# A change to a kernel

A Trainium2 kernel in raw Bass. Each change is traced through the code before it is run; then its result is given, and at the end why.

## The inputs

From the reference program:

~~~python
D_MODEL = 1024
BATCH = 1
SEQ = 256
DEPTH = 1
N_META = 16
BLK = 128
META_BLK = BLK
MLA_HEADS = 6
MLA_Q_RANK = 256
MLA_KV_RANK = 128
MLA_NOPE = 64
MLA_ROPE = 32
MLA_V = 64
ROPE_THETA = 10000.0
DIFF_HEADS = 4
DIFF_QK = 32
DIFF_V = 2 * DIFF_QK
SWA_HEADS = 6
SWA_KV_HEADS = 2
SWA_HD = 64
WINDOW = 128
REL_BUCKETS = 32
REL_MAX_DIST = 128
N_BIAS_HEADS = DIFF_HEADS + SWA_HEADS
D_FF = -(-(8 * D_MODEL) // (3 * 256)) * 256
NEG_INF = -1e30
IN_WIDTHS = (MLA_Q_RANK, MLA_KV_RANK, MLA_ROPE,
             DIFF_HEADS * 2 * DIFF_QK, DIFF_HEADS * 2 * DIFF_QK, DIFF_HEADS * DIFF_V,
             SWA_HEADS * SWA_HD, SWA_KV_HEADS * SWA_HD, SWA_KV_HEADS * SWA_HD)
D_IN = sum(IN_WIDTHS)
IN_OFFSETS = tuple(sum(IN_WIDTHS[:i + 1]) for i in range(len(IN_WIDTHS) - 1))
D_MIX = MLA_HEADS * MLA_V + DIFF_HEADS * DIFF_V + SWA_HEADS * SWA_HD
DN_HEADS = 8
DN_HEAD_DIM = 128
DN_W = DN_HEADS * DN_HEAD_DIM
DN_CONV = 4
DN_CHUNK = 64
NSA_HEADS = 16
NSA_GROUPS = 4
def setup_inputs(seed=0):
    out = dict(first_inputs(seed))
    for name, value in second_inputs(seed + 1).items():
        if name != "x":
            out[name + "_2"] = value
    return out
def setup_inputs(seed=0):
    import zlib
    import numpy as np
    out = dict(_drawn_inputs(seed))
    spreads = {}
    factors = {'attn_norm': 3.239,
     'mla_q_norm': 8.0,
     'mla_kv_norm': 8.0,
     'diff_lambda': 4.817,
     'diff_subln': 5.139,
     'swa_sinks': 22.869,
     'ffn_norm': 3.308,
     'norm_mix_2': 4.436,
     'dn_out_norm_2': 8.0,
     'nsa_q_norm_2': 8.0,
     'nsa_k_norm_cmp_2': 200.0,
     'nsa_k_norm_slc_2': 81.737,
     'nsa_k_norm_win_2': 92.607,
     'cmp_pos_k_2': 8.0,
     'cmp_pos_v_2': 29.24,
     'norm_mlp_2': 12.533}
    for name, (base, spread) in spreads.items():
        noise = np.random.default_rng([zlib.crc32(name.encode()), seed]).standard_normal(out[name].shape)
        drawn = base * np.exp(spread * noise) if base else spread * noise
        out[name] = __import__('jax').numpy.asarray(drawn.astype(out[name].dtype))
    for name, factor in factors.items():
        out[name] = (out[name] * factor).astype(out[name].dtype)
    return out
~~~

## The kernel

This version passes the check below. Parts that the changes do not touch are left out, as marked.

~~~python
import math
from contextlib import ExitStack
import numpy as np
import concourse.bass as bass
from concourse import mybir
F32 = mybir.dt.float32
I32 = mybir.dt.int32
F32R = mybir.dt.float32r
ALU = mybir.AluOpType
ACT = mybir.ActivationFunctionType
AXX = mybir.AxisListType.X
P = 128
D = 1024
KD = D // P
SEQ = 256
TT = SEQ // P
META = 16
ALL = META + SEQ
EPS = 1e-6
NEG = -1e30
MH, MQR, MKR, NOPE, ROPE, MV = 6, 256, 128, 64, 32, 64
DH, DQK, DV = 4, 32, 64
SH, SG, SD, WIN = 6, 2, 64, 128
BUCKETS, BH = 32, 10
FF1 = 2816
FT1 = FF1 // P
# ... lines 27 to 30 left out
NH2, GH = 8, 4
NSH, NSG, ND = 16, 4, 64
CL, CS, NC = 32, 16, 15
# ... lines 34 to 36 left out
HB = P // 2
PIECE = 1024
RAW, SPLIT = 5, 6
AHEAD = 4
# ... lines 41 to 45 left out
    for name, width in names:
# ... lines 47 to 61 left out
WIDTHS = {}
def _pieces(name, count, width=PIECE):
    for n in range(count):
        WIDTHS[f"{name}.{n}"] = width
FEATURES1 = ["cq0", "cq1", "ckv", "dq0", "dq1", "dk0", "dk1", "sq0", "sq1", "sq2", "sk", "kr"]
for _n in FEATURES1[:7]:
    WIDTHS["in1_" + _n] = PIECE
_pieces("in1t", 4, 2 * 384)
for _n in FEATURES1[7:]:
# ... lines 71 to 73 left out
for _js in OUT_PARTS:
    for _n in range(2):
        for _j in _js:
# ... lines 77 to 90 stand in the diff
    else:
        _pieces(_n, 4)
for _n in range(8):
    for _f in range(4 * _n, 4 * _n + 4):
        WIDTHS[f"up2.{_f}"] = PIECE
    if _n >= 1:
        for _f in range(4 * _n - 4, 4 * _n):
            WIDTHS[f"down2.{_f}"] = PIECE
for _f in range(28, 32):
    WIDTHS[f"down2.{_f}"] = PIECE
PIECES = list(WIDTHS)
WHOLE = {n for n in PIECES if n.split(".")[0] in ("mla", "cmp")}
BY_POOL = {n for n in PIECES if "." in n and n.split(".")[0] in ("dv1", "dq0", "dq1", "z0", "z1")}
INDEX = {n: i for i, n in enumerate(PIECES)}
# ... lines 105 to 107 left out
STARTS = {}
_at = 0
for _n, _w in WIDTHS.items():
# ... lines 111 to 113 left out
def build(nc, consts, params, weights, x, meta, out, line_dram):
    ctx = ExitStack()
    with ctx:
# ... lines 117 to 119 left out
        def sem(name):
            if name not in sems:
                sems[name] = ctx.enter_context(nc.semaphore(name))
            return sems[name]
        psum = ctx.enter_context(nc.psum_tensor("psum", [P, 8, 512], F32))
# ... lines 125 to 128 left out
        X = sb("X", [P, TT, D])
        hT = sb("hT", [P, 2, KD, ALL], F32R)
        ones = sb("ones", [P, P])
        st = sb("st", [P, 192])
        ARENA = 25472
        with nc.sbuf_tensor("arena", [P, ARENA], F32) as arena:
# ... lines 135 to 145 left out
        def par(name, rows=P):
            a, w = PARAM[name]
            return pbuf[0:rows, a:a + w]
        ident = cbuf[:, 0:P]
# ... lines 150 to 159 left out
        KM = 4 * ALL
# ... lines 161 to 166 left out
        att1 = lay(end, [("S", 2 * KM), ("PTm", 2 * 512), ("final", D), ("held", 3 * ALL)])
# ... lines 168 to 170 left out
        aT = both(8192, FT1, SEQ)
        two = lay(0, [("Xn", TT * D)])
# ... lines 173 to 191 left out
        junk3 = [arena[:, at:at + TT * D].rearrange("p (t n) -> p t n", t=TT) for at in (4096, end)]
# ... lines 193 to 197 left out
        turn = [0, 8]
        def bank_of(name):
# ... lines 200 to 213 stand in the diff
            ins.then_inc(bank_free[jobs[name][0]], 1)
        counts = {}
        def signal(ins, name, by=1):
            ins.then_inc(sem(name), by)
            counts[name] = counts.get(name, 0) + by
            return counts[name]
        piece_used = {}
        def used_up(eng, name):
            after = piece_used[name]
            if isinstance(after, tuple):
                eng.wait_ge(sem(after[0]), after[1])
            else:
                b, n = jobs[after]
                eng.wait_ge(bank_full[b], n + 1)
        def loaded(eng, name):
            i = INDEX[name]
            eng.wait_ge(sem(f"piece_in{i % RAW}"), 16 * (i // RAW + 1))
# ... lines 231 to 252 left out
                    got.append(dict(kind="cmp", qt=qt, hs=hs, keys=NC, meta=NC, tiles=0, name=f"cmp{qt}_{g}"))
# ... lines 254 to 280 left out
        def backwards(ps):
            src = ps[:, 0:SEQ]
# ... lines 283 to 328 left out
        def slabs(g):
            own, width = (att1, ALL) if g["kind"] in ("mla", "dif", "swa") else (nsa, SEQ)
            par_ = g["i"] % 2
            if own is nsa:
                at = (0, 4 * SEQ, nsa_third)[g["i"] % 3]
                S = arena[:, nsa_S + at:nsa_S + at + 4 * SEQ].rearrange("p (m n) -> p m n", m=4)
            else:
                S = own["S"].rearrange("p (b m n) -> p b m n", b=2, m=4)[:, par_]
# ... lines 337 to 339 left out
        sig = sb("sig", [P, 112])
        soft = sb("soft", [P, 56])
        gl = sb("gl", [P, TT, NH2])
        gcb = sb("gcb", [P, 64])
        hid = sb("hid", [P, 2, 60])
        kcT = sb("kcT", [P, 2, WIDE])
        VC = sb("VC", [P, 2, 256])
# ... lines 347 to 350 left out
        scr = sb("scr", [P, 514])
# ... lines 352 to 360 left out
        def last_turn(g):
            per = 512 // (P * g["tiles"]) if g["tiles"] else 0
            return f"tt_{g['name']}_{(len(g['hs']) - 1) // per}" if per else f"tm_{g['name']}"
        block = ctx.enter_context(nc.Block())
        @block.tensor
# ... lines 366 to 371 stand in the diff
                    turn[0] += 1
                if used[bank]:
                    pe.wait_ge(bank_free[bank], used[bank])
                jobs[name] = (bank, used[bank])
                used[bank] += 1
                return psum[:, bank, :]
# ... lines 378 to 383 stand in the diff
            def split(name):
                taken[0] = INDEX[name] + 1
                pe.wait_ge(sem("split_pool" if name in BY_POOL else "split_vector"), TURN[name])
                return split_slot(name)
# ... lines 388 to 394 left out
            arrivals = {}
# ... lines 396 to 410 left out
            def feature_product(name, cols, ps, acts=hT, ahead_of={}):
                w = [half.rearrange("p (k n) -> p k n", k=KD) for half in split(name)]
                for k in range(KD):
                    if k in ahead_of:
                        ahead_of[k]()
                    need(k)
# ... lines 417 to 423 stand in the diff
                    name = f"{unit}.{j}"
                    w = [half.rearrange("p (k n) -> p k n", k=2) for half in split(name)]
                    for job, cols in tiles:
                        for k in range(2):
                            need(2 * j + k)
                            last = three(bank_of(job)[:, 0:width], [acts[:, s, 2 * j + k, cols] for s in range(2)],
# ... lines 430 to 435 stand in the diff
                        done_with(name, last)
                    if j == 2 and amid:
                        amid()
            def scores(g):
                for n, (h, c) in enumerate(g["maps"]):
                    name, at, first, end = score_job(g, n)
# ... lines 442 to 447 left out
            def turned(g):
# ... lines 449 to 465 left out
                per = 512 // (P * g["tiles"]) if g["tiles"] else 0
# ... lines 467 to 470 left out
                    for t in range(g["tiles"]):
                        at = P * ((n % per) * g["tiles"] + t)
# ... lines 473 to 482 left out
                if g["tiles"]:
                    per = 512 // (P * g["tiles"])
# ... lines 485 to 495 left out
                    for t in range(g["tiles"]):
                        at = P * (n * g["tiles"] + t)
                        flat = PT.rearrange("p m n -> p (m n)")
                        last = mm(o, flat[:, at:at + P], vt[t], start=(t == 0 and not g["meta"]),
                                  stop=(t == g["tiles"] - 1))
# ... lines 501 to 646 left out
            def norm_turn(tag, count, src):
                pe.wait_ge(sem(tag), count)
# ... lines 649 to 656 stand in the diff
                        job = f"{tag}_{t}_{nh}"
                        if f == 0:
                            opened(job, 4 + 2 * t + nh)
                        last = three(bank_of(job), [acts[:, s, f, tiles2[t]] for s in range(2)],
                                     [h[:, 512 * nh:512 * nh + 512] for h in w], f == 0, f == tiles - 1)
                        if f == tiles - 1:
                            closed(last, job)
                    return last
# ... lines 665 to 670 stand in the diff
                            if f == tiles - 1:
                                piece_used[f"{what}.{f}"] = f"{tag}_1_1"
# ... lines 673 to 678 stand in the diff
                    done_with(f"{what}.{f}", last)
            def inverse_rows():
                pe.wait_ge(sem("rms2"), 1)
                ps = opened("rows2")
                for t in range(TT):
                    last = mm(ps[:, P * t:P * t + P], st[:, 4 + t:5 + t].to_broadcast([P, P]), ident, start=True, stop=True)
                closed(last, "rows2")
# ... lines 686 to 692 stand in the diff
                done_with(f"gate.{f}", feature_product(f"gate.{f}", tok, ps[:, 0:SEQ],
                                                       ahead_of={4: lambda: first_rows(1)} if f == 0 else {}))
                if f == 0:
                    turn[0], turn[1] = 0, 4
                closed(feature_product(f"up1.{f}", tok, ps[:, SEQ:2 * SEQ]), name)
# ... lines 698 to 722 stand in the diff
                    piece = f"{uname}.{2 * n + j}"
                    last = feature_product(piece, tok, ps[:, SEQ * j:SEQ * j + SEQ])
# ... lines 725 to 728 left out
            def conv_half(which, place, first, n):
                feature_pair(f"d{which}{first // 4}", n, f"cv_{which}{first // 2 + n}")
# ... lines 731 to 734 left out
            ksw = nsa["ksw"].rearrange("p (t n) -> p t n", t=TT)
# ... lines 736 to 746 left out
            def compressed_keys_values():
                freed(pe, "hid")
                ps = opened("kvc2")
                for s in range(2):
                    for g in range(NSG):
                        slot = g if s else 2 * (g % 2) + g // 2
                        last = mm(ps[0:NC, 256 * s + 64 * slot:256 * s + 64 * slot + 64], hid[:, s, 15 * g:15 * g + 15],
                                  par("w2k" if s == 0 else "w2v"), start=True, stop=True)
                closed(last, "kvc2")
            def compressed_keys_turned():
                ps = opened("kcT")
                pe.wait_ge(sem("kc_norm"), 1)
# ... lines 759 to 761 left out
            def queries_turned():
                pe.wait_ge(sem("nq_norm"), 2)
                for k in range(KD):
                    name = f"nqT_{k}"
                    ps = opened(name)
                    for t in range(TT):
                        last = nc.tensor.transpose(ps[:, P * t:P * t + P], Q[:, t, P * k:P * k + P], ident)
                    closed(last, name)
            def keys_turned():
                pe.wait_ge(sem("nk_norm"), 2)
                for b in range(2):
                    name = f"nkT_{b}"
                    ps = opened(name)
                    for s in range(2):
                        for t in range(TT):
                            src = ksw[:, t, 256 * b + P * s:256 * b + P * s + P]
# ... lines 778 to 799 stand in the diff
            for k in range(KD):
                freed(pe, f"nqT_{k}")
# ... lines 802 to 806 left out
            def decay_sums():
                pe.wait_ge(sem("gates"), 1)
# ... lines 809 to 855 left out
            half = [slice(0, HB), slice(HB, P)]
# ... lines 857 to 963 left out
        def _(sp):
            for t in range(TT):
                sp.dma_start(X[:, t, :], x[P * t:P * t + P, :]).then_inc(sem(f"x{t}_in"), 16)
# ... lines 967 to 969 left out
            for i, name in enumerate(PIECES):
# ... lines 971 to 978 left out
                sp.dma_start(raw[:, i % RAW, 0:w], src).then_inc(sem(f"piece_in{i % RAW}"), 16)
            for t in range(TT):
                for nh in range(2):
                    freed(sp, f"d2_{t}_{nh}")
                sp.dma_start(out[P * t:P * t + P, :], X[:, t, :]).then_inc(sem("stored"), 16)
            sp.wait_ge(sem("stored"), 16 * TT)
        @block.scalar
        def _(act):
            A = nc.scalar.activation
            act.dma_start(cbuf[:, :], consts[:, 0:NCHELD]).then_inc(sem("const_in"), 16)
            act.dma_start(att1["held"], consts[:, NCHELD:NEARLY]).then_inc(sem("const_in"), 16)
            act.dma_start(att1["S"][:, 0:NLATE - NEARLY], consts[:, NEARLY:NLATE]).then_inc(sem("const_in"), 16)
            act.dma_start(pbuf[:, :], params[:, 0:NHELD]).then_inc(sem("const_in"), 16)
            act.dma_start(att1["final"], params[:, NHELD:NPARAM]).then_inc(sem("final_in"), 16)
            at = [0]
            def first_parts(n):
                for name in PIECES[at[0]:n]:
                    at[0] += 1
                    if name in WHOLE or name in BY_POOL:
                        continue
                    whole_piece = loaded(act, name)
                    slot_free(act, name)
                    signal(A(split_slot(name)[0], whole_piece, ACT.Copy), "first_parts")
            keep_ahead[act] = first_parts
            def square_sums(src, col, junk, rows=P):
                return A(junk, src, ACT.Square, accum_out=st[0:rows, col:col + 1])
            def turned_out(name_of, dst, width, gain=lambda k: None, parted=True, ks=range(KD)):
                for k in ks:
                    name = name_of(k)
                    full(act, name)
                    g = gain(k)
                    src = bank_of(name)[:, 0:width]
                    out_ = dst[:, 0, k, 0:width] if parted else dst[:, k, 0:width]
                    ins = A(out_, src, ACT.Copy) if g is None else A(out_, src, ACT.Copy, scale=g)
                    if parted:
                        signal(ins, "turned_first")
                    else:
                        release(ins, name)
# ... lines 1017 to 1048 left out
                if g["tiles"]:
                    per = 512 // (P * g["tiles"])
                    flat = PT.rearrange("p m n -> p (m n)")
                    for j in range((nm + per - 1) // per):
                        w = P * g["tiles"] * min(per, nm - per * j)
# ... lines 1054 to 1081 left out
            act.dma_start(line_dram, att1["PTm"][0:BH, 0:2 * LINE]).then_inc(sem("lines_out"), 16)
# ... lines 1083 to 1100 left out
            def queries(dst, what, c, scale):
                full(act, f"p1_{what}{c}")
                release(A(dst[:, c, :].rearrange("p (t n) -> p t n", t=TT), backwards(bank_of(f"p1_{what}{c}")), ACT.Copy,
                          scale=scale), f"p1_{what}{c}")
# ... lines 1105 to 1157 left out
            for f in range(FT1):
                full(act, f"gu_{f}")
                freed(act, f"gu_{f}")
# ... lines 1161 to 1191 stand in the diff
                act.wait_ge(sem("conv_raw"), 8 * w + h + 2)
                signal(A(cv[:, w, h:h + 2, :], cv[:, w, h:h + 2, :], ACT.Silu), "conv_done", 2)
            def z_out(n):
                Z = dn["Z"].rearrange("p (t n) -> p t n", t=TT)
                for t in range(TT):
# ... lines 1197 to 1211 stand in the diff
                      bank_of("kcT")[:, 0:32].rearrange("p (s n) -> p s n", s=2)[:, :, 0:NC], ACT.Copy, scale=par("k_cmp")), "kcT")
            for t in range(TT):
                full(act, f"nk_{t}")
                signal(A(nsa["Z"][:, 1024 + 512 * t:1536 + 512 * t], bank_of(f"nk_{t}"), ACT.Square), "k_squares")
# ... lines 1216 to 1242 left out
            for t in range(TT):
                for q in range(2):
# ... lines 1245 to 1247 left out
                    ins = A(sqb, bank_of(name), ACT.Square)
# ... lines 1249 to 1317 left out
            for j in range(FT2 // 2):
                name = f"up_{j}"
                full(act, name)
                if j >= 4:
                    act.wait_ge(sem("hidden2"), j - 3)
# ... lines 1323 to 1327 left out
        def _(pool):
            nc.gpsimd.memset(ones[:, :], 1.0).then_inc(sem("ones"), 1)
            nc.gpsimd.memset(att1["PTm"], 0.0).then_inc(sem("meta_zero"), 1)
# ... lines 1331 to 1349 left out
            def pool_parts(names):
                for name in names:
# ... lines 1352 to 1354 left out
                    nc.gpsimd.tensor_copy(first, whole_piece).then_inc(sem("pool_first"), 1)
# ... lines 1356 to 1376 left out
            for j in range(FT2 // 2):
# ... lines 1378 to 1381 left out
                nc.gpsimd.tensor_tensor(a2[:, 1, 2 * j:2 * j + 2, :], v, a2[:, 0, 2 * j:2 * j + 2, :].bitcast(F32), ALU.subtract)\
                    .then_inc(sem("hidden2"), 1)
        @block.vector
        def _(dve):
            V_ = nc.vector
            def link(ins):
                n = signal(ins, "vector_step")
                dve.wait_ge(sem("vector_step"), n)
            def step(ins):
                signal(ins, "vector_step")
            def settle():
                dve.wait_ge(sem("vector_step"), counts["vector_step"])
            at = [0]
            def second_parts(n):
                for name in PIECES[at[0]:n]:
# ... lines 1397 to 1400 left out
                    dve.wait_ge(sem("first_parts"), TURN[name])
# ... lines 1402 to 1404 left out
            def turned_rest(name_of, dst, width, gain=lambda k: None, ks=range(KD)):
                for k in ks:
                    name = name_of(k)
                    full(dve, name)
                    turned[0] += 1
                    dve.wait_ge(sem("turned_first"), turned[0])
                    first, second = dst[:, 0, k, 0:width].bitcast(F32), dst[:, 1, k, 0:width]
                    src = bank_of(name)[:, 0:width]
                    g = gain(k)
                    if g is None:
                        release(V_.tensor_tensor(second, src, first, ALU.subtract), name)
                    else:
                        release(V_.scalar_tensor_tensor(out=second, in0=src, scalar=g, in1=first,
                                                        op0=ALU.mult, op1=ALU.subtract), name)
            turned = [0]
            def inv_sqrt(y, v, a, b, tag=None):
                step(V_.tensor_scalar(y.bitcast(I32), v.bitcast(I32), -0.5, 1597463007.0, ALU.mult, ALU.add))
                link(V_.tensor_scalar(b, v, -0.5, None, ALU.mult))
                for _n in range(3):
                    newton(y, a, b, tag if _n == 2 else None)
# ... lines 1425 to 1442 left out
            def residual(names_, last=False):
                for t, nh, name in names_:
                    full(dve, name)
                    xs = X[:, t, 512 * nh:512 * nh + 512]
                    release(V_.tensor_tensor(xs, bank_of(name), xs, ALU.add), name)
                if not last:
                    for t, nh, name in names_:
                        freed(dve, name)
# ... lines 1451 to 1642 left out
                signal(V_.tensor_tensor(aT[:, 1, f, :], u, aT[:, 0, f, :].bitcast(F32), ALU.subtract), "hidden1")
            freed(dve, "rows2")
            for f in range(FT1):
                full(dve, f"gu_{f}")
                release(V_.tensor_tensor(ffn1["gu"].rearrange("p (s n) -> p s n", s=4)[:, f % 4, :], bank_of(f"gu_{f}"),
                                         ffn1["rows"], ALU.mult), f"gu_{f}")
# ... lines 1649 to 1671 stand in the diff
                for g in range(NSG):
                    r = 64 * (g % 2)
                    src = bank_of(name)[r:r + 64, SEQ * (g // 2):SEQ * (g // 2) + SEQ]
                    for odd in range(2):
                        o = 64 * odd
                        view = bass.AP(tensor=src.tensor, offset=src.offset + odd,
                                       ap=[src.ap[0], [2, 16], [CS, NC]])
                        pos = par("pos_k" if s_ == 0 else "pos_v")[o:o + 64, :]
                        ins = V_.tensor_tensor(blk[o:o + 64, s_, :, g, :], view, bc(pos, [64, 16, NC]), ALU.add)
                        if g == NSG - 1 and odd == 1:
# ... lines 1682 to 1700 stand in the diff
                name = f"cv_{which}{first // 2 + n}"
                full(dve, name)
                both = [(first + 2 * n + j, bank_of(name)[:, SEQ * j:SEQ * j + SEQ]) for j in range(2)]
                for h, raw in both:
                    step(V_.tensor_scalar(cv[:, w, h, :], raw, taps[:, 8 * w + h, 3:4], None, ALU.mult))
                settle()
                for back in (1, 2, 3):
                    for h, raw in both:
                        o = cv[:, w, h, back:SEQ]
                        ins = V_.scalar_tensor_tensor(out=o, in0=raw[:, 0:SEQ - back], scalar=taps[:, 8 * w + h, 3 - back:4 - back],
                                                      in1=o, op0=ALU.mult, op1=ALU.add)
                        if back < 3:
                            step(ins)
                        else:
                            signal(ins, "conv_raw")
                    if back < 3:
# ... lines 1717 to 1730 stand in the diff
            dve.wait_ge(sem("vc_zero"), 1)
            for n in range(4):
                a = 256 + 128 * (n % 2)
                ins = V_.tensor_copy(VC[32 * n:32 * n + NC, :, 64 * n:64 * n + 64],
# ... lines 1735 to 1737 left out
                else:
                    release(ins, "kvc2")
            link(V_.tensor_tensor(scr[0:NC, 0:256], kcn[0:NC, :], kcn[0:NC, :], ALU.mult))
            link(V_.tensor_reduce(st[0:NC, 64:68], scr[0:NC, 0:256].rearrange("p (h d) -> p h d", d=ND), AXX, ALU.add))
# ... lines 1742 to 1748 stand in the diff
                for t in range(TT):
                    freed(dve, f"nq{n}_{t}")
            dve.wait_ge(sem("q_squares"), 4)
            link(V_.tensor_reduce(st[:, 64:96], junk.rearrange("p (h d) -> p h d", d=ND), AXX, ALU.add))
            inv_rms(st[:, 96:128], st[:, 64:96], ND, st[:, 128:160], st[:, 160:192])
            link(V_.tensor_scalar(st[:, 96:128], st[:, 96:128], ND ** -0.5, None, ALU.mult))
# ... lines 1755 to 1761 stand in the diff
            dve.wait_ge(sem("kc_norm"), 1)
            link(V_.tensor_reduce(st[:, 64:80], nsa["Z"][:, 1024:2048].rearrange("p (h d) -> p h d", d=ND), AXX, ALU.add))
            inv_rms(st[:, 80:96], st[:, 64:80], ND, st[:, 128:144], st[:, 160:176])
# ... lines 1765 to 1770 stand in the diff
            def finish_two(g):
                c0 = g["first"]
# ... lines 1773 to 1778 left out
                gates = sig[:, 16 + 48 * t:64 + 48 * t].rearrange("p (s h b) -> p h s b", s=2, b=3)[:, h0:h0 + 2, :, b_]
# ... lines 1780 to 1803 left out
            def decay_rows(t, q):
                name = f"gr_{t}_{q}"
                full(dve, name)
                for n in range(GH):
                    s_ = slice(P * n, P * n + P)
                    h = 8 * t + GH * q + n
                    ins = V_.tensor_scalar(E4[:, 2 * t + q, s_], bank_of(name)[:, s_], gcb[:, h:h + 1], 0.0, ALU.subtract, ALU.min)
# ... lines 1811 to 1987 left out
    turned = [np.concatenate([m[:HB].T, m[:HB].T]) for m in steps]
# ... lines 1989 to 2005 left out
    half = BUCKETS // 2
    nf = np.maximum(n, half).astype(np.float32)
# ... lines 2008 to 2030 left out
    for name, src in [("subln", "diff_subln"), ("nsa_q", "nsa_q_norm_2"), ("k_cmp", "nsa_k_norm_cmp_2"),
                      ("k_slc", "nsa_k_norm_slc_2"), ("k_win", "nsa_k_norm_win_2")]:
# ... lines 2033 to 2038 left out
    for name, src in [("pos_k", "cmp_pos_k_2"), ("pos_v", "cmp_pos_v_2")]:
# ... lines 2040 to 2066 left out
    for n, what in enumerate(FEATURES1):
# ... lines 2068 to 2077 left out
    down1 = a["w_down"][0].reshape(FT1, P, D).transpose(1, 0, 2)
# ... lines 2079 to 2084 left out
    (q, k, v, z, _b, _a, nq, kc, vc, ks, vs, kw, vw, _g, gd, gn) = np.split(w, np.cumsum(sizes)[:-1], axis=1)
# ... lines 2086 to 2114 left out
    ins = {k: nc.dram_tensor(k, v.shape, F32, kind="ExternalInput").ap() for k, v in arrays.items()}
# ... lines 2116 to 2120 left out
~~~

## The check

Each version is built for the chip and then run in the instruction-level simulator with its race detector on. The run must end, and the outputs must be finite and agree with the reference within bounds. A version can fail by a data race, a semaphore race, a deadlock, NaN or inf, wrong values, a read of memory that it has not written, or a refusal by the build. The simulator fills memory that was never written with NaN and refuses most reads of bytes that still belong to an earlier tile.

## Change 1, to the kernel above

~~~diff
--- before.py
+++ after.py
@@ -77,14 +77,15 @@
             WIDTHS[f"out1_{_n}.{_j}"] = PIECE
 for _f in range(FT1):
     WIDTHS[f"gate.{_f}"] = WIDTHS[f"up1.{_f}"] = PIECE
-    if _f >= 5 and _f % 4 == 1:
+    if _f >= 5 and _f % 4 == 1 and _f < FT1 - 1:
         for _g in range(_f - 5, _f - 1):
             WIDTHS[f"down1.{_g}"] = PIECE
-for _g in range(FT1 - 2, FT1):
+for _g in range(FT1 - 6, FT1):
     WIDTHS[f"down1.{_g}"] = PIECE
-_pieces("kvc", 4)
+_pieces("qnsa0", 4)
 _pieces("small", 1, KD * 64)
-for _n in ["dk0.0", "dk0.1", "qnsa0", "cmp", "dk0.2", "dk0.3", "qnsa1", "dk1.0", "dk1.1", "ksw", "dk1.2", "dk1.3", "vsw", "dv0", "dv1", "dq0", "dq1", "z0", "z1",
+for _n in ["kvc", "dk0.0", "dk0.1", "qnsa1.0", "qnsa1.1", "cmp", "qnsa1.2", "qnsa1.3", "dk0.2", "dk0.3", "ksw",
+           "dk1.0", "dk1.1", "vsw", "dk1.2", "dk1.3", "dv0", "dv1", "dq0", "dq1", "z0", "z1",
            "gn0", "gn1", "gd0", "gd1", "pn0", "pn1", "pd0", "pd1", "out2_0", "out2_1"]:
     if "." in _n:
         WIDTHS[_n] = PIECE
@@ -200,14 +201,21 @@
             return psum[:, jobs[name][0], :]
         job_piece = {}
         keep_ahead = {}
+        at_most = {}
+        def beyond(name):
+            i, n = job_piece[name], 0
+            while i < len(PIECES) and n < AHEAD:
+                n += PIECES[i].split(".")[0] != "cmp"
+                i += 1
+            return min(i, at_most.get(name, i))
         def full(eng, name):
             if eng in keep_ahead:
-                keep_ahead[eng](job_piece[name] + AHEAD)
+                keep_ahead[eng](beyond(name))
             b, n = jobs[name]
             eng.wait_ge(bank_full[b], n + 1)
         def freed(eng, name):
             if eng in keep_ahead:
-                keep_ahead[eng](job_piece[name] + AHEAD)
+                keep_ahead[eng](beyond(name))
             b, n = jobs[name]
             eng.wait_ge(bank_free[b], n + 1)
         def release(ins, name):
@@ -366,6 +374,7 @@
         def _(pe):
             mm = nc.tensor.matmul
             taken = [1 - AHEAD]
+            limit = [None]
             def opened(name, bank=None):
                 if bank is None:
                     bank = turn[0] % turn[1]
@@ -378,6 +387,8 @@
             def closed(ins, name):
                 ins.then_inc(bank_full[jobs[name][0]], 1)
                 job_piece[name] = taken[0]
+                if limit[0] is not None:
+                    at_most[name] = INDEX[limit[0]] + 1
             def whole(name):
                 taken[0] = INDEX[name.split(".")[0] + ".0"]
                 return loaded(pe, name)
@@ -417,7 +428,7 @@
                     last = three(ps, [h[:, k, :] for h in w], [acts[:, s, k, cols] for s in range(2)],
                                  k == 0, k == KD - 1)
                 return last
-            def token_products(unit, tiles, acts, width=512, amid=None):
+            def token_products(unit, tiles, acts, width=512, amid=None, again=False):
                 for job, cols in tiles:
                     opened(job)
                 for j in range(4):
@@ -430,6 +441,8 @@
                                          [h[:, k, :] for h in w], j == 0 and k == 0, j == 3 and k == 1)
                         if j == 3:
                             closed(last, job)
+                    if again:
+                        continue
                     if j == 3:
                         piece_used[name] = tiles[-1][0]
                     else:
@@ -649,8 +662,7 @@
                 pe.wait_ge(sem(tag + "_act"), 1)
                 transposes_of(src, lambda k: f"{tag}_{k}")
             tok = slice(0, SEQ)
-            def down(what, f0, nf, tag, tiles, acts, ready):
-                ready(f0, nf)
+            def down(what, f0, nf, tag, tiles, acts, ready, before_last=None):
                 def halves(f, t):
                     w = split(f"{what}.{f}")
                     for nh in range(2):
@@ -665,6 +677,10 @@
                 if f0 + nf == tiles:
                     for t in range(TT):
                         for f in range(f0, f0 + nf):
+                            if t == 0:
+                                ready(f, 1)
+                            if t == 1 and f == tiles - 1 and before_last:
+                                before_last()
                             last = halves(f, t)
                             if t == 0:
                                 continue
@@ -673,6 +689,7 @@
                             else:
                                 done_with(f"{what}.{f}", last)
                     return
+                ready(f0, nf)
                 for f in range(f0, f0 + nf):
                     for t in range(TT):
                         last = halves(f, t)
@@ -686,7 +703,7 @@
             def hidden1(f0, nf):
                 pe.wait_ge(sem("hidden1"), f0 + nf)
             def hidden2(f0, nf):
-                pe.wait_ge(sem("hidden2"), (f0 + nf) // 2)
+                pe.wait_ge(sem("hidden2"), (f0 + nf + 1) // 2)
             for f in range(FT1):
                 name = f"gu_{f}"
                 ps = opened(name)
@@ -698,25 +715,38 @@
                 piece_used[f"up1.{f}"] = name
                 if f == 0:
                     inverse_rows()
-                if f >= 5 and f % 4 == 1:
+                if f >= 5 and f % 4 == 1 and f < FT1 - 1:
                     down("down1", f - 5, 4, "d1", FT1, aT, hidden1)
-            down("down1", FT1 - 2, 2, "d1", FT1, aT, hidden1)
-            turn[0], turn[1] = 0, 8
-            norm_turn("norm3", 1, two["Xn"].rearrange("p (t n) -> p t n", t=TT))
+            def tile_turned(t):
+                src = two["Xn"].rearrange("p (t n) -> p t n", t=TT)
+                for n in range(4):
+                    pe.wait_ge(sem("norm3"), 2 * t + 1 + n // 2)
+                    name = f"norm3_{t}_{n}"
+                    ps = opened(name)
+                    for j in range(2):
+                        k = 2 * n + j
+                        last = nc.tensor.transpose(ps[:, P * j:P * j + P], src[:, t, P * k:P * k + P], ident)
+                        arrivals[k] = name
+                    closed(last, name)
+            def first_tile_turned():
+                limit[0] = "qnsa0.1"
+                tile_turned(0)
+            limit[0] = f"down1.{FT1 - 1}"
+            down("down1", FT1 - 6, 6, "d1", FT1, aT, hidden1, first_tile_turned)
+            turn[1] = 8
             def two_tokens(uname, tag, acts=hT, amid=None):
                 token_products(uname, [(f"{tag}_{t}", tiles2[t]) for t in range(TT)], acts, amid=amid)
-            def small_products():
+            def small_products(t):
                 split("small.0")
                 w = parts[:, PART["small.0"] % SPLIT, :, 0:KD * 64].rearrange("p s (k n) -> p s k n", k=KD)
-                for t in range(TT):
-                    ps = opened(f"small_{t}")
-                    for k in range(KD):
-                        a, b = (hT[:, s, k, tiles2[t]] for s in range(2))
-                        if k < KD - 1:
-                            mm(ps[:, 0:P], a, w[:, :, k, :], start=(k == 0), stop=False)
-                        mm(ps[:, 0:64], b, w[:, 0, k, :], start=False, stop=False)
-                    closed(mm(ps[:, 0:P], a, w[:, :, KD - 1, :], start=False, stop=True), f"small_{t}")
-                piece_used["small.0"] = "small_1"
+                ps = opened(f"small_{t}")
+                for k in range(KD):
+                    a, b = (hT[:, s, k, tiles2[t]] for s in range(2))
+                    if k < KD - 1:
+                        mm(ps[:, 0:P], a, w[:, :, k, :], start=(k == 0), stop=False)
+                    mm(ps[:, 0:64], b, w[:, 0, k, :], start=False, stop=False)
+                closed(mm(ps[:, 0:P], a, w[:, :, KD - 1, :], start=False, stop=True), f"small_{t}")
+                piece_used["small.0"] = f"small_{t}"
             def feature_pair(uname, n, name):
                 ps = opened(name)
                 for j in range(2):
@@ -778,22 +808,28 @@
                             at = SEQ * s + P * t
                             last = nc.tensor.transpose(ps[:, at:at + P], src, ident)
                     closed(last, name)
+            limit[0] = "kvc.0"
+            token_products("qnsa0", [("nq0_0", tiles2[0])], hT, again=True)
+            small_products(0)
+            tile_turned(1)
+            limit[0] = None
+            token_products("qnsa0", [("nq0_1", tiles2[1])], hT)
+            small_products(1)
             for n in range(2):
                 feature_pair("kvc", n, f"kvc_{n}")
-            small_products()
+            limit[0] = "qnsa1.1"
             conv_half("k", 0, 0, 0)
+            limit[0] = None
             compressed_hidden()
-            two_tokens("qnsa0", "nq0")
-            compressed_keys_values()
+            two_tokens("qnsa1", "nq1", amid=compressed_keys_values)
             conv_half("k", 0, 0, 1)
-            two_tokens("qnsa1", "nq1")
             compressed_keys_turned()
+            two_tokens("ksw", "nk")
+            queries_turned()
             conv_half("k", 0, 4, 0)
-            two_tokens("ksw", "nk")
-            conv_half("k", 0, 4, 1)
-            queries_turned()
             two_tokens("vsw", "nv")
             keys_turned()
+            conv_half("k", 0, 4, 1)
             for what in EARLY:
                 conv_half(*what)
             freed(pe, "kcT")
@@ -1161,31 +1197,43 @@
                 signal(A(gu[:, f % 4, 0, :], gu[:, f % 4, 0, :], ACT.Silu), "silu1")
                 act.wait_ge(sem("gated1"), f + 1)
                 signal(A(aT[:, 0, f, :], gu[:, f % 4, 1, :], ACT.Copy), "hidden1_first")
-            for t in range(TT):
+            Xn = two["Xn"].rearrange("p (t n) -> p t n", t=TT)
+            def tile_sums(t):
                 for nh in range(2):
+                    s_ = slice(512 * nh, 512 * nh + 512)
                     freed(act, f"d1_{t}_{nh}")
-                signal(square_sums(X[:, t, :], t, junk3[0][:, t, :]), "sq3")
-            for t in range(TT):
-                act.wait_ge(sem("gained"), t + 1)
-                signal(square_sums(two["Xn"].rearrange("p (t n) -> p t n", t=TT)[:, t, :], 2 + t, junk3[1][:, t, :]), "sq3")
-            act.wait_ge(sem("rms3"), 1)
-            Xn = two["Xn"].rearrange("p (t n) -> p t n", t=TT)
-            signal(A(Xn[:, 1, :], Xn[:, 1, :], ACT.Copy, scale=st[:, 7:8]), "norm3_act")
-            turned_out(lambda k: f"norm3_{k}", hT, SEQ, lambda k: par("norm_mix")[:, k:k + 1])
-            first_parts(job_piece["small_1"] + AHEAD)
-            act.wait_ge(sem("small_in"), 1)
-            signal(A(sig[:, :], sig[:, :], ACT.Exp, scale=-1.0), "small_exp")
-            signal(A(soft[:, 16:32], soft[:, 16:32], ACT.Exp, scale=-1.0), "small_exp")
-            signal(A(soft[:, 48:56], par("a_log"), ACT.Exp), "small_exp")
-            act.wait_ge(sem("small_exp"), 3)
-            signal(A(soft[:, 16:32], soft[:, 16:32], ACT.Ln, bias=1.0), "small_ln")
+                    signal(A(junk3[0][:, t, s_], X[:, t, s_], ACT.Square, scale=D ** -0.5,
+                             accum_out=st[:, 2 * t + nh:2 * t + nh + 1]), "sq3")
+                    act.wait_ge(sem("gained"), 2 * t + nh + 1)
+                    signal(A(junk3[1][:, t, s_], Xn[:, t, s_], ACT.Square, scale=D ** -0.5,
+                             accum_out=st[:, 24 + 2 * t + nh:25 + 2 * t + nh]), "sq3")
+            def tile_out(t):
+                for n in range(4):
+                    name = f"norm3_{t}_{n}"
+                    full(act, name)
+                    for j in range(2):
+                        k = 2 * n + j
+                        signal(A(hT[:, 0, k, P * t:P * t + P], bank_of(name)[:, P * j:P * j + P], ACT.Copy,
+                                 scale=par("norm_mix")[:, k:k + 1]), "turned_first")
+            tile_sums(0)
+            tile_out(0)
+            tile_sums(1)
+            tile_out(1)
+            def small_exponents():
+                first_parts(beyond("small_1"))
+                act.wait_ge(sem("small_in"), 1)
+                signal(A(sig[:, :], sig[:, :], ACT.Exp, scale=-1.0), "small_exp")
+                signal(A(soft[:, 16:32], soft[:, 16:32], ACT.Exp, scale=-1.0), "small_exp")
+                signal(A(soft[:, 48:56], par("a_log"), ACT.Exp), "small_exp")
+                act.wait_ge(sem("small_exp"), 3)
+                signal(A(soft[:, 16:32], soft[:, 16:32], ACT.Ln, bias=1.0), "small_ln")
             act.wait_ge(sem("x2"), 2)
             Q = nsa["Q"].rearrange("p (t n) -> p t n", t=TT)
             ksw = nsa["ksw"].rearrange("p (t n) -> p t n", t=TT)
             VV = nsa["VV"].rearrange("p (t n) -> p t n", t=TT)
             cv = dnp["cv"].rearrange("p (w h n) -> p w h n", w=3, h=NH2)
             def conv_pieces(w, first, half):
-                first_parts(job_piece[f"cv_{'kvq'[w]}{first // 2 + half}"] + AHEAD)
+                first_parts(beyond(f"cv_{'kvq'[w]}{first // 2 + half}"))
             def silu_conv(w, first, half):
                 conv_pieces(w, first, half)
                 h = first + 2 * half
@@ -1197,15 +1245,18 @@
                     name = f"z{n}_{t}"
                     full(act, name)
                     release(A(Z[:, t, 512 * n:512 * n + 512], bank_of(name), ACT.Silu), name)
-            full(act, "hid")
-            hid_in = bank_of("hid")[:, 0:128].rearrange("p (s n) -> p s n", s=2)[:, :, 0:60]
-            release(A(hid[:, :, :], hid_in, ACT.Gelu_apprx_tanh), "hid")
-            for n in range(2):
+            def queries_out(n):
                 for t in range(TT):
                     name = f"nq{n}_{t}"
                     full(act, name)
                     signal(A(nsa["O"][:, D * t + 512 * n:D * t + 512 * n + 512], bank_of(name), ACT.Square), "q_squares")
                     release(A(Q[:, t, 512 * n:512 * n + 512], bank_of(name), ACT.Copy), name)
+            queries_out(0)
+            small_exponents()
+            full(act, "hid")
+            hid_in = bank_of("hid")[:, 0:128].rearrange("p (s n) -> p s n", s=2)[:, :, 0:60]
+            release(A(hid[:, :, :], hid_in, ACT.Gelu_apprx_tanh), "hid")
+            queries_out(1)
             full(act, "kcT")
             act.wait_ge(sem("kc_zero"), 1)
             release(A(kcT[:, :, 0:NC],
@@ -1649,23 +1700,67 @@
                 hidden_rest(f)
             dve.wait_ge(sem("final_in"), 16)
             Xn = two["Xn"].rearrange("p (t n) -> p t n", t=TT)
+            def tile_gained(t):
+                for nh in range(2):
+                    s_ = slice(512 * nh, 512 * nh + 512)
+                    residual([(t, nh, f"d1_{t}_{nh}")])
+                    signal(V_.tensor_tensor(Xn[:, t, s_], X[:, t, s_], att1["final"][:, s_], ALU.mult), "gained")
+            def tile_scaled(t):
+                v0, v1, y = st[:, 30 + t:31 + t], st[:, 28 + t:29 + t], st[:, 6 + t:7 + t]
+                a, b = st[:, 8:9], st[:, 9:10]
+                dve.wait_ge(sem("sq3"), 4 * t + 4)
+                link(V_.scalar_tensor_tensor(out=v0, in0=st[:, 2 * t:2 * t + 1], scalar=EPS, in1=st[:, 2 * t + 1:2 * t + 2],
+                                             op0=ALU.add, op1=ALU.add))
+                link(V_.scalar_tensor_tensor(out=v1, in0=v0, scalar=EPS, in1=st[:, 24 + 2 * t:25 + 2 * t],
+                                             op0=ALU.mult, op1=ALU.add))
+                link(V_.tensor_tensor(v1, v1, st[:, 25 + 2 * t:26 + 2 * t], ALU.add))
+                step(V_.tensor_scalar(y.bitcast(I32), v1.bitcast(I32), -0.5, 1597463007.0, ALU.mult, ALU.add))
+                link(V_.tensor_scalar(b, v1, -0.5, None, ALU.mult))
+                for _n in range(3):
+                    link(V_.scalar_tensor_tensor(out=a, in0=y, scalar=y, in1=b, op0=ALU.mult, op1=ALU.mult))
+                    link(V_.scalar_tensor_tensor(out=y, in0=a, scalar=1.5, in1=y, op0=ALU.add, op1=ALU.mult))
+                dve.wait_ge(sem("gained"), 2 * t + 2)
+                for nh in range(2):
+                    s_ = slice(512 * nh, 512 * nh + 512)
+                    signal(V_.tensor_scalar(Xn[:, t, s_], Xn[:, t, s_], y, None, ALU.mult), "norm3")
+            def tile_rest(t):
+                for n in range(4):
+                    name = f"norm3_{t}_{n}"
+                    full(dve, name)
+                    for j in range(2):
+                        k = 2 * n + j
+                        turned[0] += 1
+                        dve.wait_ge(sem("turned_first"), turned[0])
+                        half = slice(P * t, P * t + P)
+                        ins = V_.scalar_tensor_tensor(out=hT[:, 1, k, half], in0=bank_of(name)[:, P * j:P * j + P],
+                                                      scalar=par("norm_mix")[:, k:k + 1], in1=hT[:, 0, k, half].bitcast(F32),
+                                                      op0=ALU.mult, op1=ALU.subtract)
+                        if j == 0:
+                            step(ins)
+                        else:
+                            release(ins, name)
             for t in range(TT):
-                residual([(t, nh, f"d1_{t}_{nh}") for nh in range(2)])
-                signal(V_.tensor_tensor(Xn[:, t, :], X[:, t, :], att1["final"], ALU.mult), "gained")
-            dve.wait_ge(sem("sq3"), 2)
-            link(V_.tensor_scalar(st[:, 0:2], st[:, 0:2], 1.0 / D, EPS, ALU.mult, ALU.add))
-            link(V_.tensor_scalar(st[:, 24:26], st[:, 0:2], EPS, None, ALU.mult))
-            dve.wait_ge(sem("sq3"), 4)
-            link(V_.scalar_tensor_tensor(out=st[:, 2:4], in0=st[:, 2:4], scalar=1.0 / D, in1=st[:, 24:26],
-                                         op0=ALU.mult, op1=ALU.add))
-            inv_sqrt(st[:, 4:8], st[:, 0:4], st[:, 24:28], st[:, 28:32], "rms3")
-            dve.wait_ge(sem("gained"), 2)
-            signal(V_.tensor_scalar(Xn[:, 0, :], Xn[:, 0, :], st[:, 6:7], None, ALU.mult), "norm3")
+                tile_gained(t)
+                tile_scaled(t)
+                tile_rest(t)
+            inv_sqrt(st[:, 4:6], st[:, 30:32], st[:, 0:2], st[:, 24:26])
             for t in range(TT):
                 signal(V_.scalar_tensor_tensor(out=X[:, t, :], in0=X[:, t, :], scalar=st[:, 4 + t:5 + t], in1=att1["final"],
                                                op0=ALU.mult, op1=ALU.mult), "x2")
-            turned_rest(lambda k: f"norm3_{k}", hT, SEQ, lambda k: par("norm_mix")[:, k:k + 1])
             blk = nsa["blk"].rearrange("p (s l g n) -> p s l g n", s=2, l=16, g=NSG)
+            for t in range(TT):
+                full(dve, f"small_{t}")
+                ps = bank_of(f"small_{t}")
+                rest = scr[:, 64 * t:64 * t + 64]
+                link(V_.tensor_copy(rest, ps[:, 64:P]))
+                link(V_.tensor_tensor(rest[:, 8:16], rest[:, 8:16], par("dt"), ALU.add))
+                step(V_.tensor_tensor(sig[:, 16 + 48 * t:64 + 48 * t], ps[:, 16:64], rest[:, 16:64], ALU.add))
+                step(V_.tensor_tensor(sig[:, 8 * t:8 * t + 8], ps[:, 0:8], rest[:, 0:8], ALU.add))
+                release(V_.tensor_tensor(soft[:, 8 * t:8 * t + 8], ps[:, 8:16], rest[:, 8:16], ALU.add), f"small_{t}")
+            freed(dve, "small_0")
+            freed(dve, "small_1")
+            link(V_.tensor_scalar(soft[:, 32:48], soft[:, 0:16], -1.0, None, ALU.mult))
+            signal(V_.tensor_tensor(soft[:, 16:32], soft[:, 0:16], soft[:, 32:48], ALU.max), "small_in")
             for s_ in range(2):
                 name = f"kvc_{s_}"
                 full(dve, name)
@@ -1682,19 +1777,14 @@
                             release(ins, name)
                         else:
                             step(ins)
-            for t in range(TT):
-                full(dve, f"small_{t}")
-                ps = bank_of(f"small_{t}")
-                rest = scr[:, 64 * t:64 * t + 64]
-                link(V_.tensor_copy(rest, ps[:, 64:P]))
-                link(V_.tensor_tensor(rest[:, 8:16], rest[:, 8:16], par("dt"), ALU.add))
-                step(V_.tensor_tensor(sig[:, 16 + 48 * t:64 + 48 * t], ps[:, 16:64], rest[:, 16:64], ALU.add))
-                step(V_.tensor_tensor(sig[:, 8 * t:8 * t + 8], ps[:, 0:8], rest[:, 0:8], ALU.add))
-                release(V_.tensor_tensor(soft[:, 8 * t:8 * t + 8], ps[:, 8:16], rest[:, 8:16], ALU.add), f"small_{t}")
-            freed(dve, "small_0")
-            freed(dve, "small_1")
-            link(V_.tensor_scalar(soft[:, 32:48], soft[:, 0:16], -1.0, None, ALU.mult))
-            signal(V_.tensor_tensor(soft[:, 16:32], soft[:, 0:16], soft[:, 32:48], ALU.max), "small_in")
+            dve.wait_ge(sem("small_ln"), 1)
+            link(V_.tensor_scalar(sig[:, :], sig[:, :], 1.0, None, ALU.add))
+            link(V_.reciprocal(sig[:, :], sig[:, :]))
+            link(V_.scalar_tensor_tensor(out=soft[:, 0:16], in0=soft[:, 0:16], scalar=0.0, in1=soft[:, 16:32],
+                                         op0=ALU.max, op1=ALU.add))
+            link(V_.tensor_scalar(soft[:, 48:56], soft[:, 48:56], -1.0, None, ALU.mult))
+            signal(V_.tensor_tensor(gl[:, :, :], soft[:, 0:16].rearrange("p (t h) -> p t h", t=TT),
+                                    soft[:, 48:56].unsqueeze(1).to_broadcast([P, TT, NH2]), ALU.mult), "gates")
             cv = nsa["cv"].rearrange("p (w h n) -> p w h n", w=3, h=NH2)
             taps = par("conv").rearrange("p (h j) -> p h j", j=4)
             def convolve(which, w, first, n):
@@ -1717,14 +1807,6 @@
                         settle()
                 release(V_.tensor_copy(scr[:, 512 + n:513 + n], bank_of(name)[:, 0:1]), name)
             convolve("k", 0, 0, 0)
-            dve.wait_ge(sem("small_ln"), 1)
-            link(V_.tensor_scalar(sig[:, :], sig[:, :], 1.0, None, ALU.add))
-            link(V_.reciprocal(sig[:, :], sig[:, :]))
-            link(V_.scalar_tensor_tensor(out=soft[:, 0:16], in0=soft[:, 0:16], scalar=0.0, in1=soft[:, 16:32],
-                                         op0=ALU.max, op1=ALU.add))
-            link(V_.tensor_scalar(soft[:, 48:56], soft[:, 48:56], -1.0, None, ALU.mult))
-            signal(V_.tensor_tensor(gl[:, :, :], soft[:, 0:16].rearrange("p (t h) -> p t h", t=TT),
-                                    soft[:, 48:56].unsqueeze(1).to_broadcast([P, TT, NH2]), ALU.mult), "gates")
             full(dve, "kvc2")
             kv2 = bank_of("kvc2")
             link(V_.tensor_copy(kcn[0:NC, :], kv2[0:NC, 0:256]))
@@ -1742,7 +1824,6 @@
             inv_rms(st[0:NC, 68:72], st[0:NC, 64:68], ND, st[0:NC, 72:76], st[0:NC, 76:80])
             k4 = kcn[0:NC, :].rearrange("p (h d) -> p h d", d=ND)
             signal(V_.tensor_tensor(k4, k4, bc(st[0:NC, 68:72], [NC, NSG, ND]), ALU.mult), "kc_norm")
-            convolve("k", 0, 0, 1)
             Q = nsa["Q"].rearrange("p (t n) -> p t n", t=TT)
             junk = nsa["O"]
             for n in range(2):
@@ -1755,7 +1836,7 @@
             for t in range(TT):
                 v = Q[:, t, :].rearrange("p (h d) -> p h d", d=ND)
                 signal(V_.tensor_tensor(v, v, bc(st[:, 96 + 16 * t:112 + 16 * t], [P, NSH, ND]), ALU.mult), "nq_norm")
-            convolve("k", 0, 4, 0)
+            convolve("k", 0, 0, 1)
             for t in range(TT):
                 freed(dve, f"nk_{t}")
             dve.wait_ge(sem("k_squares"), 2)
@@ -1765,6 +1846,7 @@
             for t in range(TT):
                 v = nsa["ksw"][:, 512 * t:512 * t + 512].rearrange("p (h d) -> p h d", d=ND)
                 signal(V_.tensor_tensor(v, v, bc(st[:, 80 + 8 * t:88 + 8 * t], [P, 8, ND]), ALU.mult), "nk_norm")
+            convolve("k", 0, 4, 0)
             convolve("k", 0, 4, 1)
             for what in EARLY:
                 convolve(*what)
~~~

### Trace

1. The hunks in order.
 - Pieces: `down1.16..21` become one last run of six. The order becomes `qnsa0`, `small`, `kvc`, `dk0.0/1`, `qnsa1.0/1`, `cmp`, `qnsa1.2/3`, `dk0.2/3`, `ksw`, `dk1.0/1`, `vsw`, `dk1.2/3`.
 - `beyond` and `at_most` cap the conversion look-ahead; `closed` records `limit[0]`.
 - `token_products(again=)`, `down(before_last=)` and a rounded-up `hidden2`.
 - PE: `tile_turned` replaces `norm_turn("norm3")`, with two transposes per bank. `qnsa0` and `small` run per token tile, then reordered products.
 - ACT: `tile_sums`, `tile_out`, then `queries_out(0)`, `small_exponents`, `hid`, `queries_out(1)`.
 - DVE: `tile_gained`, `tile_scaled`, `tile_rest`; small and gates move before `kvc` and `convolve`; two convolutions move.

2. Piece list. `_f` = 5, 9, 13, 17 place `down1.0..15`; `_f` = 21 is excluded. The tail `range(16, 22)` gives the rest, so each name occurs once. PE's `down` calls have the same guards. Apart from `cmp`, the piece order matches the PE order through `dk1.3`.

3. Six pieces in `SPLIT = 6` slots. Does the t = 0 pass over `down1.16..21` block? `down1.20` and `.21` take the slots of `gate.21` and `up1.21`, released by the two products of `gu_21`. The t = 0 pass frees nothing, so converting `qnsa0.0` at `d1_0_0` would wait on `down1.16`, which t = 1 releases. `limit[0] = down1.21` caps `d1_0_*` at INDEX+1, so that conversion is not attempted there.

4. `first_tile_turned` runs before `down1.21` at t = 1, under `limit = qnsa0.1`. It waits for `norm3` 1 and 2. These need `d1_0_0/1`, which closed at t = 0, then ACT's four `sq3` increments. No wait there depends on the last t = 1 product. Pieces `qnsa0.0/1` take the slots of `down1.16/17`, already consumed at t = 1.

5. Banks. `turn` is reset after `gu_0`; `rows2` takes bank 0 and, from f = 1, `gu_f` takes f % 4. After `gu_21`, `turn` is 22, so `norm3_0_0..3` take 2, 3, 0, 1, each behind `bank_free`. The still-open `d1_1_*` are in banks 6 and 7. With `turn[1] = 8`: `nq0_0` takes 2, `small_0` 3, `norm3_1_*` 4..7, `nq0_1` 0, `small_1` 1. Banks 4..7 wait for the `d1` releases, and the residuals precede `norm3` 3.

6. Conversions for the split `qnsa0`. PE needs `qnsa0.2/3` and `small.0` before it opens `norm3_1_0`. `full(act, "norm3_1_0")` first converts up to `at_most` = `kvc.0`, then waits; DVE's `tile_rest(1)` does the same. Earlier work, `tile_sums(1)` and `tile_scaled(1)`, needs only `d1_1_*`. Six pieces `qnsa0.0..3`, `small.0`, `kvc.0` fill the six slots; `kvc.1` waits for `qnsa0.0`, released in the second pass. Because `again` skips release on the first pass, no piece is freed early. `small.0` ends with `piece_used` = `small_1`.

7. Look-ahead at `cmp`. `small_1` reaches `kvc.3`; ACT gets there in `small_exponents` before waiting for `small_in`. DVE's `kvc_0` and `kvc_1` ask for pieces up to `qnsa1.1`; ACT produces them at the start of `full(act, "hid")`. Later pieces need raw slots that PE frees in `compressed_hidden`. That needs `kvc_1` released by DVE, and DVE stops at `qnsa1.1`; `cv_k0` is limited there too. ACT sits in the `hid` look-ahead while PE proceeds. `dk0.2/3` reuse `dk0.0/1`, consumed before `hid`. No cycle appears.

8. `amid=compressed_keys_values`. At j = 2 PE waits for `hid`, released by ACT's Gelu. `qnsa1.2` gets its second part at DVE's `full("kvc2")`. That look-ahead also asks for `ksw.0`, converted by ACT in `queries_out(1)` after `hid`. `qnsa1.3` comes before `ksw.0` in the list, so `nq1_*` can close. `kcT` waits for `kc_norm`, which DVE issues before the `nq` work. The parts of ACT between `nk` and the transposed queries are left out, so bank order beyond `nqT_7` cannot be followed there.

9. Arithmetic. `scale=D ** -0.5` squared gives each half's mean share. `v0` = s0 + EPS + s1; `v1` = v0·EPS + w0, then + w1. The old code formed sum/D + EPS·(mean + EPS): equal. Newton uses a = y·y·b with b = -0.5v, then y = (a + 1.5)·y. The later `inv_sqrt` reads `st[30:32]`, both v0 values, into `st[4:6]` for `x2`. Its scratch 0:2 and 24:26 is read out by then.

10. Semaphores. `gained` counts 1..4 and ACT waits 2t+nh+1. `sq3` counts four per tile and DVE waits 4t+4, so ACT's reads of `Xn` end before the in-place scaling. `norm3` counts two per tile; PE waits 2t+1+n//2, and n = 0, 1 cover columns 0..511. `turned_first` counts eight per tile on both sides. `norm3_act` and `rms3` lose their printed waits together.

11. Each new RAW pair in `tile_scaled` is linked; the `step` on `y` is covered by the following `link` count. Scalars are `[P,1]` SBUF operands or immediates. `y.bitcast(I32)` has the form `inv_sqrt` uses.

12. `hT`. `tile_out(0)` writes columns 0:128 after `norm3_0_n`, behind all gate and up products on PE. `tile_out(1)` writes 128:256 after PE's first-tile products, which read 0:128: disjoint. `need(k)` is left out, but `arrivals[k]` holds the tile's job, whose release follows both DVE subtractions of the bank.

13. A bank shared by two readers. ACT signals after j = 0 and goes on to read columns 128:256 of `norm3_t_n`; DVE's j = 0 waits only for that first signal, then reads columns 0:128 of the same bank. Nothing orders ACT's j = 1 read with DVE's j = 0 read. Under "PSUM bank collisions" the Trainium skill says ScalarE and VectorE reads of one bank and quadrant collide even at disjoint columns. On silicon this is a hazard. As data it is a read against a read: no byte changes, and DVE's read of `hT[0]` is ordered. Whether the simulator's detector reports it is not shown.

14. Arena reuse. ACT reaches `Q` and `O` only after `x2` ≥ 2, which DVE issues after `tile_rest(1)`, hence after PE's last read of `Xn`. DVE's `blk` and `cv` writes follow `x2` in its own queue. `sig` and `soft` keep the chain `small_in`, `small_ln`, `gates`.

15. `hidden2`: f = 28 waits 15, f = 29 waits 15, f = 30 and 31 wait 16, matching two tiles per increment. `hidden1` at f waits f+1.

16. Weighing. The look-ahead caps remove the six-slot deadlocks, counts agree, and the values are equivalent. The first possible fault is the read-read bank sharing of step 13, timing dependent and without a data conflict. Second is the unseen ACT order around the `nqT` banks. The riskiest closed access is `qnsa0.0` over `down1.16`, closed by the wait in `slot_free`. The forecast is a pass, with the bank conflict as the main alternative.

Verdict before the run: it passes the check (chance of passing: 62 in 100).

### Result

The version failed with a data race.

~~~text
PsumBankConflict: PSUM bank conflict (core 0): DVE READ(psum) and the earlier Activation READ(psum) both use PSUM bank 2, partitions 0-31, and nothing orders them: the earlier instruction is Activation instruction #290 and engine DVE is only synchronized with Activation instructions through #289.
Prior Instruction I-8207 : ACT Activation out=[dt.float32r@hT_set+272:[[4352, 128], [1, 128]]] in=[dt.float32@psum_set+1152:[[4096, 128], [1, 128]], 0, dt.float32@pbuf_set+17:[[457, 128], [1, 1]], 0] func=ActivationFunctionType.Copy  update:S[turned_first]++1
Current Instruction I-10442 : DVE TensorScalarPtr wait:S[turned_first]>=25 out=[dt.float32r@hT_set+2176:[[4352, 128], [1, 128]]] in=[dt.float32@psum_set+1024:[[4096, 128], [1, 128]], dt.float32@pbuf_set+16:[[457, 128], [1, 1]], dt.float32@hT_set:[[4352, 128], [1, 128]]] op0=AluOpType.mult reverse0=False op1=AluOpType.subtract reverse1=False apply_transpose=False is_tensor_scalar_addr=False is_scalar_tensor_tensor=True is_tensor_tensor_scan=False negate_second_output=False  update:S[vector_step]++1
~~~

## Trying a fix

Step 13 found this: in bank 2, Activation I-8207 reads offset 1152 (j = 1 of norm3_0_0) while DVE I-10442 reads 1024 after turned_first >= 25, the j = 0 signal. DVE must wait for both signals before its first read; only tile_rest lacks this.

~~~diff
--- before.py
+++ after.py
@@ -1728,8 +1728,8 @@
                     name = f"norm3_{t}_{n}"
                     full(dve, name)
+                    turned[0] += 2
+                    dve.wait_ge(sem("turned_first"), turned[0])
                     for j in range(2):
                         k = 2 * n + j
-                        turned[0] += 1
-                        dve.wait_ge(sem("turned_first"), turned[0])
                         half = slice(P * t, P * t + P)
                         ins = V_.scalar_tensor_tensor(out=hT[:, 1, k, half], in0=bank_of(name)[:, P * j:P * j + P],
~~~

One wait per bank now counts both ACT reads, so both DVE reads follow them. The total stays eight per tile, and ACT's second signal needs nothing from DVE after full, so no cycle arises. The main risk is a fault that this one hid: ACT now fills nsa["O"] and Q before hid, and the arena layout behind them is left out, as is part of the ACT order. A pass is more likely than not. Chance of passing: 70 in 100.

The patched version failed with a data race.

~~~text
RaceCondition: Single-core race (core 0)
WRITE(st) without proper synchronization with prior op READ(st) which is DVE instruction #578, but this WRITE is only synchronized with DVE instructions through #577.
Prior Instruction I-10673 : DVE TensorTensor wait:S[vector_step]>=204 out=[dt.float32@arena_set:[[25472, 15], [1, 256]]] in=[dt.float32@arena_set:[[25472, 15], [1, 256]], dt.float32@st_set+68:[[192, 15], [1, 4], [0, 64]]] op=AluOpType.mult  update:S[kc_norm]++1
Current Instruction I-10682 : DVE TensorReduce wait:S[q_squares]>=4 out=[dt.float32@st_set+64:[[192, 128], [1, 32]]] in=[dt.float32@arena_set+23424:[[25472, 128], [64, 32], [1, 64]]] op=AluOpType.add axis=AxisListType.X  update:S[vector_step]++1
~~~

### A second try, on top of the first

The bank conflict is gone; the run now reaches a second fault of change 1 that it hid. I-10673 is the kc_norm product: it reads st[0:NC, 68:72] (st+68) and increments kc_norm, not vector_step. I-10682 is the query reduction, which writes st[:, 64:96] over those columns after only q_squares >= 4. That count orders ACT, not DVE #578, so DVE is known only through #577. Before the change, convolve("k", 0, 0, 1) stood between them, and its step and settle calls covered the product. Moving it removed that order. The repair can wait for the product itself: `kc_norm` >= 1 before the reduction. The later printed kc_norm wait comes too late. After nq_norm and nk_norm a convolution still follows, whose settle calls give the order.

~~~diff
--- before.py
+++ after.py
@@ -1831,4 +1831,5 @@
                     freed(dve, f"nq{n}_{t}")
             dve.wait_ge(sem("q_squares"), 4)
+            dve.wait_ge(sem("kc_norm"), 1)
             link(V_.tensor_reduce(st[:, 64:96], junk.rearrange("p (h d) -> p h d", d=ND), AXX, ALU.add))
             inv_rms(st[:, 96:128], st[:, 64:96], ND, st[:, 128:160], st[:, 160:192])
~~~

The product increments kc_norm at its end, so the reduction cannot write st[68:72] before the read is over. The wait asks only for an earlier DVE instruction, changes no count and cannot close a cycle. The k reduction writes columns 64:80 after settled convolution steps. The remaining risk lies in moved work that has not yet been checked: the left-out ACT order around nqT and the convolutions, and arena reuse. A pass is likelier than a third fault. Chance of passing: 75 in 100.

The patched version passed the check.

The first run confirms the bank wait, which removed the conflict but did not pass alone. The second confirms that the `kc_norm` wait closes the race left. Both cure missing orders, and the rest of the change stays. What is given up is the overlap of DVE's j = 0 subtraction with ACT's j = 1 copy of the same bank, which was the fault itself. No other printed place needs mending. The patched version was not run on a chip.

## Why change 1 failed

The rule that decides the first case comes from the Trainium skill's PSUM page: two engines on one bank and quadrant must be ordered, reads and disjoint columns included. Before the change, `turned_out` made one ACT read per bank and `turned_rest` waited for it, so a count of one was enough. If the reads overlap on a chip, that page reports `PSUM_COLLISION`, status 1004 and mostly wrong data for colliding readers.

The second rule is the check's: it does not take queue order on VectorE as proof that one instruction's read is complete before the next one's write. A wait that counts the reader or a later DVE compute instruction is such a proof. The `kc_norm` product had this from the steps and `settle` calls of `convolve("k", 0, 0, 1)`, until that call moved.

The trace in hindsight. Step 13 found the exact pair and stated correctly that nothing orders ACT's j = 1 read with DVE's j = 0 read. It then went wrong at "As data it is a read against a read: no byte changes". The skill page that it cited says colliding readers mostly receive wrong data. It also left open whether the detector reports such a pair; the result settles that it does.

Step 16 carried the error on by calling the fault "timing dependent and without a data conflict" and ranking it below a pass. The detector needs only a missing order. Step 5 was right about the banks. Step 16's other worry, the `nqT` banks, met no fault in the run that passed.

The trace missed the second fault. Step 1 noted that two convolutions move, and step 11 checked only the RAW pairs inside `tile_scaled`. The moved call had also ordered a read of `st` before a later write. The run with the bank wait alone shows that this missing order fails the check by itself.

To carry over. When a change lets two engines use one PSUM bank and quadrant, check that every access by one is ordered against every access by the other, in either direction, with reads and disjoint columns included. An order between the accesses to matching columns alone is not enough. When it moves a call that contains waits, check which reads and writes on either side relied on them.
